# A change to a kernel

A Trainium2 kernel in raw Bass. Each change is traced through the code before it is run; then its result is given, and at the end why.

## The inputs

From the reference program:

~~~python
D_MODEL = 1024
BATCH = 1
SEQ = 512
DEPTH = 1
EPS = 1e-6
A_GROUPS = 8
A_GROUP_DIM = D_MODEL // A_GROUPS
A_WIDTH = A_GROUPS * A_GROUP_DIM
CHUNK = 128
B_HEADS = 8
B_HEAD_DIM = D_MODEL // 16
B_V_DIM = 2 * B_HEAD_DIM
QK_WIDTH = B_HEADS * 2 * B_HEAD_DIM
B_WIDTH = B_HEADS * B_V_DIM
Q_BLOCK = 128
IN_COLS = 2 * A_WIDTH + 2 * QK_WIDTH + B_WIDTH
N_GROUPS = 4
EXPERTS_PER_GROUP = 8
N_EXPERTS = N_GROUPS * EXPERTS_PER_GROUP
TOP_K = 2
D_EXPERT = D_MODEL // 4
MOE_BLOCK = 128
CHUNK_2 = 64
SB_BLOCK = 128
DN_HEADS = 4
DN_DK = 128
DN_DV = 128
DN_CONV = 4
SB_HEADS = 8
SB_DH = 64
DN_WIDTH = DN_HEADS * DN_DV
SB_WIDTH = SB_HEADS * SB_DH
N_BRANCH = 2
A_QKV1 = 2 * DN_HEADS * DN_DK + DN_WIDTH
A_Z1 = A_QKV1 + DN_WIDTH
A_B1 = A_Z1 + DN_HEADS
A_A1 = A_B1 + DN_HEADS
B_QKV1 = A_A1 + 3 * SB_WIDTH
B_Z1 = B_QKV1 + SB_WIDTH
G1 = B_Z1 + N_BRANCH * D_MODEL
PROJ_WIDTH = G1
_drawn_inputs = setup_inputs
def setup_inputs(seed=0):
    out = dict(first_inputs(seed))
    for name, value in second_inputs(seed + 1).items():
        if name != "x":
            out[name + "_2"] = value
    return out
def setup_inputs(seed=0):
    import zlib
    import numpy as np
    out = dict(_drawn_inputs(seed))
    spreads = {}
    factors = {'v_norm_g': 3.841,
     'b_s': 3.051,
     'q_norm_g': 4.395,
     'k_norm_g': 2.943,
     'lambda_k1': 5.281,
     'lambda_q2': 5.657,
     'sub_norm_g': 4.047,
     'b_gate': 3.865,
     'b_rg': 6.009,
     'b_re': 4.889,
     'norm_gain_2': 5.877,
     'b_gate_2': 8.0,
     'dn_out_gain_2': 8.0,
     'sb_q_gain_2': 8.0,
     'sb_k_gain_2': 8.0}
    for name, (base, spread) in spreads.items():
        noise = np.random.default_rng([zlib.crc32(name.encode()), seed]).standard_normal(out[name].shape)
        drawn = base * np.exp(spread * noise) if base else spread * noise
        out[name] = __import__('jax').numpy.asarray(drawn.astype(out[name].dtype))
    for name, factor in factors.items():
        out[name] = (out[name] * factor).astype(out[name].dtype)
    return out
~~~

## The kernel

This version passes the check below. Parts that the changes do not touch are left out, as marked.

~~~python
import collections
from contextlib import ExitStack
import concourse.bass as bass
import concourse.mybir as mybir
F32 = mybir.dt.float32
# ... lines 6 to 11 stand in the diff
MUL, ADD, SUB, MAX, MIN = ALU.mult, ALU.add, ALU.subtract, ALU.max, ALU.min
P = 128
BANKS = 8
BANK = 512
EPS = 1e-6
NEG = -1.0e30
class Signal:
    def __init__(self, sem, step=1):
        self.sem, self.step, self.count, self.at, self.counting = sem, step, 0, {}, True
    def mark(self, *event):
        self.count += self.step
        if event:
            assert self.counting or self.at[event] >= self.count, event
            if self.counting:
                self.at[event] = self.count
        return self.sem, self.step
    def also(self, *event):
        if self.counting:
            self.at[event] = self.count
    def now(self):
        return self.sem, self.count
    def __getitem__(self, event):
        event = event if isinstance(event, tuple) else (event,)
        return self.sem, self.at.get(event, 0) if self.counting else self.at[event]
# ... lines 36 to 38 left out
    def wait_ge(self, sem, value):
        if value > self.past.get(sem.name, 0):
            self.past[sem.name] = value
            self.e.wait_ge(sem, value)
class Counting:
    def matmul(self, *a, **k):
        return self
# ... lines 46 to 54 left out
class Banks:
    def __init__(self):
        self.of = {}
        self.begin()
    def begin(self):
        self.full, self.inside, self.before = collections.deque(range(BANKS)), [None] * BANKS, {}
    def take(self, key):
        b = self.full.popleft()
        self.before[key], self.inside[b], self.of[key] = self.inside[b], key, b
    def filled(self, key):
        self.full.append(self.of[key])
def build(nc, x, norm1_g, w_in, v_norm_g, w_s, b_s, q_norm_g, k_norm_g, lambda_q1, lambda_k1,
# ... lines 67 to 71 left out
    sb = lambda name, shape, dt=F32: ctx.enter_context(nc.sbuf_tensor(name, shape, dt))
    SEQ, D = x.shape[1], x.shape[2]
    NT = SEQ // P
    KD = D // P
    HB = 4
    UNIT = 2048
# ... lines 78 to 81 left out
    NG, NE = w_rg.shape[2], w_re.shape[2]
# ... lines 83 to 85 left out
    CAP = 64
    EXTRA = (SEQ * TOPK) // (CAP + 1)
    PAIRS = NE // 2
# ... lines 89 to 91 left out
    SBH, SBD = 8, sb_q_gain_2.shape[1]
    TAPS = conv_w_2.shape[1]
    LEAD = TAPS - 1
    LEVELS = 6
    NB = 2 * DH
    N16 = NT * DH
    NH = DH * DK
    xn_dram = nc.dram_tensor("xn_scratch", [SEQ, D], F32, kind="Internal").ap()
    gate_dram = nc.dram_tensor("gate_scratch", [KD, P, SEQ], F32, kind="Internal").ap()
    x2_dram = nc.dram_tensor("x2_scratch", [SEQ, D], F32, kind="Internal").ap()
    NR, NS = 3, 2
    raw = sb("raw", [P, NR, UNIT])
    with nc.sbuf_tensor("w_plain", [P, 2 * NS, UNIT], F32) as w_plain:
        pass
    whi = sb("whi", [P, NS, UNIT], F32R)
    wlo = sb("wlo", [P, NS, UNIT], F32R)
    with nc.sbuf_tensor("h_plain", [P, 4, UNIT], F32) as h_plain:
        pass
    hthi = sb("hthi", [P, KD, SEQ], F32R)
    htlo = sb("htlo", [P, KD, SEQ], F32R)
    with nc.sbuf_tensor("y_plain", [P, 2, KD, SEQ], F32) as y_plain:
        pass
    yhi = sb("yhi", [P, KD, SEQ], F32R)
    ylo = sb("ylo", [P, KD, SEQ], F32R)
    m_all = sb("merged", [P, KD * SEQ])
    W = sb("work", [P, 4, UNIT])
    T = sb("scratch", [P, 5632])
    C = sb("consts", [P, 1536])
    SM = sb("smalls", [P, 2360])
    SI = sb("small_ints", [P, 192], I32)
# ... lines 122 to 127 stand in the diff
        return ap.unsqueeze(len(ap.shape)).broadcast_to(shape)
    def as_f32(ap):
        return ap.bitcast(F32)
    def tiles(ap):
        return ap.rearrange("p (i n) -> p i n", i=NT)
    def heads(ap):
        return ap.rearrange("p (h n) -> p h n", h=DH)
# ... lines 135 to 140 left out
    def piece(whole, at, limit, shape):
# ... lines 142 to 144 left out
        a = whole[:, at[0]:at[0] + n]
        at[0] += n
        assert at[0] <= limit, at
# ... lines 148 to 151 left out
    tmp_ = lambda *shape: piece(T, t_at, 5632, shape)
    ident, ones, upper, vcols = const(P), const(P), const(P), const(P)
    level = [const(P) for _ in range(LEVELS)]
# ... lines 155 to 157 left out
    def column(name, ap, n):
        at = v_at[0]
# ... lines 160 to 162 left out
    for name, ap, n in (
# ... lines 164 to 170 left out
        at = column(name, ap, n)
        column_loads.append((vrows[at:at + n, :], ap))
    for name, g in (("q1", q_norm_g), ("k1", k_norm_g), ("q2", sb_q_gain_2), ("k2", sb_k_gain_2)):
        at = column(name, g, 1)
# ... lines 175 to 177 left out
    g1, gv, bg, g2, g3, bg2 = (columns[n] for n in ("g1", "gv", "bg", "g2", "g3", "bg2"))
# ... lines 179 to 314 left out
    pe, ve, ac, po = (Signal(sem(f"{n}_done")) for n in ("tensor", "vector", "scalar", "pool"))
# ... lines 316 to 329 left out
    bank = Banks()
    def inside(*key):
        return PS[:, bank.of[key] if not pe.counting else 0, :]
    def emptied(key):
        done = ("out", *(key or ()))
        return ve[done] if done in ve.at else ac[done] if done in ac.at else (pe.sem, 0)
# ... lines 336 to 377 left out
    osg = T[:, 0:DE]
    oht = T[:, DE:DE + 2 * P].rearrange("p (k n) -> p k n", k=2)
    OVT, OVU, OVD = PS[:, 0:2, :], PS[:, 2, :], PS[:, 4:6, :]
    NAT = tiles(W[:, 0:3, :].rearrange("p a n -> p (a n)"))
    UB = T[:, 1024:1024 + 2 * (SEQ + 4)].rearrange("p (u n) -> p u n", u=2)
    SGB = T[:, 2560:2560 + 2 * SEQ].rearrange("p (u n) -> p u n", u=2)
    CV = W[:, 3, :].rearrange("p (c n) -> p c n", c=HB)
    bat = T[0:NB, 3584:3584 + SEQ]
    ZA = m_all[:, 0:UNIT].rearrange("p (c n) -> p c n", c=HB)
    ZB = m_all[:, UNIT:2 * UNIT].rearrange("p (c n) -> p c n", c=HB)
    places = [T[:, n * BANK:(n + 1) * BANK] for n in range(11)]
# ... lines 389 to 396 left out
    beside_nat = {"qb": raw[:, 1, :], "kb": raw[:, 2, :]}
    PAUSE = 5
    spread = lambda a, i: bc(by_tile(a, i), [P, DH, DK])
    each = lambda a: a.unsqueeze(1).broadcast_to([P, DH, P])
    O = NAT[:, :, 2 * NH:3 * NH]
    sq_out = T[:, 0:UNIT]
    tmp2 = T[:, UNIT:UNIT + 2 * BANK].rearrange("p (u n) -> p u n", u=2)
    SQ2 = T[:, 0:UNIT]
# ... lines 405 to 419 stand in the diff
        def fresh(*key):
            bank.take(key)
            on.wait_ge(*emptied(bank.before[key]))
            return PS[:, bank.of[key], :]
        def turn(o, i):
            n = i.shape[0]
            return e.transpose(o, i, ident[0:n, 0:n])
# ... lines 427 to 430 left out
        def normalise_by_tile(tag):
            on.wait_ge(*po["ident"])
            for k in range(KD):
                bank.take((tag, k))
            for i in range(NT):
                on.wait_ge(*(ve[tag, "xs", i] if i < NT - 1 else ac[tag, "xs", i]))
                for k in range(KD):
                    if i == 0:
                        on.wait_ge(*emptied(bank.before[tag, k]))
                    m = turn(PS[:, bank.of[tag, k], i * P:i * P + P], xs[:, i, k * P:k * P + P])
                    if i == NT - 1:
                        m.then_inc(*pe.mark(tag, k))
                        bank.filled((tag, k))
        def turn_tile(i):
            on.wait_ge(*ve["out", "wo", 1, i])
            for a in range(2):
                ps = fresh("x1t", i, a)
# ... lines 448 to 451 left out
        def router(i):
            of = slice(i * (NG + NE), (i + 1) * (NG + NE))
# ... lines 454 to 463 left out
        def part(name, b, kh, turned, hi, lo, ready=None, by_k=None):
# ... lines 465 to 467 left out
            for c in range(HB):
# ... lines 469 to 472 left out
                for k in range(HB):
# ... lines 474 to 477 left out
                    if kh == 0 and k == 0:
                        on.wait_ge(*emptied(bank.before[key]))
# ... lines 480 to 495 left out
        def product(name, b, turned, hi, lo, ready=None, by_k=None, first=0):
# ... lines 497 to 499 left out
        def natural_in_steps(name, b, ready):
# ... lines 501 to 503 left out
            for c0 in range(0, HB, 2):
                for c in (c0, c0 + 1):
                    bank.take((name, b, c))
                for kh in range(n):
                    for c in (c0, c0 + 1):
                        cols, key = slice(c * P, c * P + P), (name, b, c)
                        wh, wl = parts[kh]
                        for k in range(HB):
# ... lines 512 to 514 left out
                            if kk == 0:
                                on.wait_ge(*emptied(bank.before[key]))
# ... lines 517 to 526 left out
        on.wait_ge(*po["ident"])
        ps = fresh("vectors")
        e.transpose(ps[:, 0:P], vrows[:, :], ident).then_inc(*pe.mark("vectors"))
# ... lines 530 to 653 left out
        ps = fresh("biases")
# ... lines 655 to 658 left out
        for _ in part("wo", 1, 0, False, hthi, htlo, by_k=merged):
# ... lines 660 to 673 left out
        ps = fresh("rank")
# ... lines 675 to 677 left out
        e.matmul(rp, upper, both5, start=True, stop=False, skip_group_check=True)
# ... lines 679 to 683 left out
        ps = fresh("info")
# ... lines 685 to 689 left out
        ps = fresh("info weights")
# ... lines 691 to 703 left out
        def up(m, a):
# ... lines 705 to 711 left out
            for k in range(KD):
                for x in range(2):
                    rows_ = slice(x * CAP, x * CAP + CAP)
# ... lines 715 to 726 left out
        def down(m):
            u, j = m % 2, unit["down", m][0]
            w = [raw_place(j + x).rearrange("p (k n) -> p k n", k=2) for x in range(2)]
            for half in range(2):
# ... lines 731 to 735 left out
                for k in range(2):
                    for x in range(2):
                        rows_ = slice(x * CAP, x * CAP + CAP)
# ... lines 739 to 802 left out
        ps = fresh("ba")
# ... lines 804 to 808 left out
        ps = fresh("dta")
# ... lines 810 to 812 left out
        for _ in part("za", 0, 0, True, hthi, htlo, h_ready):
            pass
        ps = fresh("bat")
# ... lines 816 to 821 left out
        for _ in part("za", 0, 1, True, hthi, htlo, h_ready):
            pass
        ps = fresh("sums")
# ... lines 825 to 836 left out
        for _ in part("zb", 0, 0, True, hthi, htlo, h_ready):
# ... lines 838 to 860 left out
        def turn_weighted(i):
            on.wait_ge(*ve["kb", i])
            turn4(i, "kbT", heads(NAT[:, i, NH:2 * NH]))
        def delta_tile(i):
            kT_, kbT, _, qdT, _, dec, MT, TI, TT, qkT, nwT, GR = sets[i % 2]
# ... lines 866 to 896 left out
            for c in range(2):
                R = slice(64 * c, 64 * c + 64)
# ... lines 899 to 917 left out
                m.then_inc(*pe.mark(("qS", c), i))
# ... lines 919 to 939 left out
        for n, _ in enumerate(part("zb", 0, 1, True, hthi, htlo, h_ready)):
# ... lines 941 to 949 left out
        for _ in beside:
            pass
        def delta_output():
            on.wait_ge(*ve["O"])
            for h in range(DH):
# ... lines 955 to 958 left out
                bank.filled(("ya2", h))
        def product_around(name, b, hi, lo, ready, early):
            j0, n = unit[name, b]
            for c in range(HB):
                bank.take((name, b, c))
            for kh in range(2):
                j = j0 + kh
                wh, wl = halves(j)
                for c in range(HB):
# ... lines 968 to 970 left out
                    if kh == 0:
                        on.wait_ge(*emptied(bank.before[key]))
                    for k in range(HB):
                        kk, cols = kh * HB + k, slice(c * P, c * P + P)
                        m = passes(PS[:, bank.of[key], :], hi[:, kk, cols], lo[:, kk, cols], wh[:, k, :],
                                   wl[:, k, :], kk == 0, kk == KD - 1)
                    if kh:
                        m.then_inc(*pe.mark(*key))
                        bank.filled(key)
                    elif c == HB - 1:
                        m.then_inc(*pe.mark("unit", j))
                if kh == 0:
                    early()
            pe.also("unit", j)
# ... lines 985 to 1042 stand in the diff
            product("u2a", b, True, yhi[:, 0:4, :], ylo[:, 0:4, :], by_k=lambda k: ve["ya2", k])
        for b in range(2):
            product("g2b", b, True, hthi, htlo, h_ready)
        for b in range(2):
            product("u2b", b, True, yhi[:, 4:8, :], ylo[:, 4:8, :], by_k=lambda k: ve["yb2", k])
        for b in range(2):
            product("out", b, False, hthi, htlo, by_k=lambda k: ve["merged2", k])
    def vector(e):
        on = Waits(e)
        tt, ts, stt = e.tensor_tensor, e.tensor_scalar, e.scalar_tensor_tensor
        t_at[0] = TEMPORARIES
        next_unit = [0]
        def settle():
            on.wait_ge(*ve.now())
        def red(o, a, op, neg=False):
            return e.tensor_reduce(o, a, AX_X, op, negate=neg)
        def split():
            j = next_unit[0]
            next_unit[0] += 1
            hi, lo = split_place(j)
            on.wait_ge(*ac["hi", j])
            tt(lo, raw_place(j), as_f32(hi), SUB).then_inc(*ve.mark("lo", j))
        def mean_square(tag, n, count):
            ts(rms_tmp[:, 0:n], stat[tag][0], 1.0 / count, EPS, MUL, ADD).then_inc(*ve.mark("mean", tag))
# ... lines 1067 to 1069 left out
        def inverse_root(tag, n):
            v, _, y, h = (rms_tmp[:, i * 32:i * 32 + n] for i in range(4))
            r = stat[tag][1]
            on.wait_ge(*ac["root", tag])
            stt(h, y, -0.5, y, MUL, MUL).then_inc(*ve.mark())
# ... lines 1075 to 1077 left out
            stt(r, h, 1.5, y, ADD, MUL).then_inc(*ve.mark())
            return r
        def normalise(tag, gains, before=()):
# ... lines 1081 to 1085 left out
            for i in range(NT - 1):
                ts(xs[:, i, :], s[:, i, :], r[:, i:i + 1], None, MUL).then_inc(*ve.mark(tag, "xs", i))
# ... lines 1088 to 1090 left out
            for k in range(KD):
                on.wait_ge(*ac["hi", tag, k])
# ... lines 1093 to 1110 left out
        on.wait_ge(*ac["ba hi"])
        tt(wbal, wba, as_f32(wbah), SUB).then_inc(*ve.mark("ba split"))
        for b in range(2):
# ... lines 1114 to 1126 left out
            for g in range(4):
# ... lines 1128 to 1139 left out
                on.wait_ge(*ac["ya hi", gg])
                tt(ylo[:, gg, :], tmp, as_f32(yhi[:, gg, :]), SUB).then_inc(*ve.mark("ya", gg))
# ... lines 1142 to 1151 left out
        ts(lam3[0:1, :], lam3[0:1, :], -LAM_INIT, None, ADD).then_inc(*ve.mark("lam"))
        def gains_and_distances():
            on.wait_ge(*pe["nlam"])
            e.tensor_copy(nlam, inside("nlam")[:, 0:1]).then_inc(*ve.mark("out", "nlam"))
            ts(sg8, sg, 1.0 - LAM_INIT, None, MUL).then_inc(*ve.mark())
            for n, a in (("q1", gq8["q1"]), ("q2", gq8["q2"])):
                ts(a, columns[n], HD ** -0.5, None, MUL).then_inc(*ve.mark("gains"))
# ... lines 1159 to 1161 left out
        def scores(b, n):
            h, i = steps[n]
            u, w = n % DEEP, P * (i + 1)
            if i == 0:
                on.wait_ge(*po["dist"])
                on.wait_ge(*pe["turned", "k", b, HB - 1])
                settle()
                ts(BI, dist, 2.0 ** (-8.0 * (b * 4 + h + 1) / HEADS1), None, MUL).then_inc(*ve.mark())
# ... lines 1170 to 1177 left out
            red(ring3[:, u, 0:2], S_[:, u, :, 0:w], MAX, neg=True).then_inc(*ve.mark("max", b, n))
# ... lines 1179 to 1434 left out
        for n in range(2):
            of = slice(n * NT, (n + 1) * NT)
# ... lines 1437 to 1575 left out
        for n in range(2):
            part, tag = NAT[:, :, n * NH:(n + 1) * NH], f"len{n}"
# ... lines 1578 to 1604 left out
        def weigh_turned(i):
# ... lines 1606 to 1608 left out
            tt(Kn, Kn, spread(betaf, i), MUL).then_inc(*ve.mark("kb", i))
            tt(Qn, Qn, spread(egc, i), MUL).then_inc(*ve.mark("qd", i))
        def differences(i):
# ... lines 1612 to 1615 left out
            ts(dec, dec, 0.0, None, MIN).then_inc(*ve.mark("dec", i))
        def delta_tile(i):
            kT_, kbT, _, qdT, _, dec, MT, TI, TT, qkT, nwT, GR = sets[i % 2]
# ... lines 1619 to 1625 left out
            tt(BT, MT, each(level[0]), MUL).then_inc(*ve.mark())
            settle()
            tt(TT, each(ident), BT, SUB).then_inc(*ve.mark("TT", i, 0))
            yield
            settle()
            tt(BT, MT, each(level[1]), MUL).then_inc(*ve.mark("BT", i, 1))
# ... lines 1632 to 1635 left out
            for l in range(1, LEVELS):
                if l < LEVELS - 1:
                    on.wait_ge(*pe[("Q", l), i])
                    tt(BT, MT, each(level[l + 1]), MUL).then_inc(*ve.mark("BT", i, l + 1))
# ... lines 1640 to 1657 left out
            for c in range(2):
                R = slice(64 * c, 64 * c + 64)
                on.wait_ge(*pe[("wS", c), i])
                if c:
                    on.wait_ge(*pe[("qS", 0), i])
                elif i:
                    on.wait_ge(*pe[("qS", 1), i - 1])
                settle()
                tt(vn[R], u_[R], heads(inside(("wS", c), i))[R], ADD).then_inc(*ve.mark("out", ("wS", c), i))
# ... lines 1667 to 1669 left out
                on.wait_ge(*pe[("qS", c), i])
# ... lines 1671 to 1688 left out
        def beside_steps():
            for name in ("qb", "kb"):
# ... lines 1691 to 1706 left out
                tt(d, d, bc(r, [P, 32, SBD]), MUL).then_inc(*ve.mark(name, 0, "normed"))
# ... lines 1708 to 1722 left out
        while chains:
            for c in list(chains):
# ... lines 1725 to 1727 left out
        for _ in beside:
# ... lines 1729 to 1739 left out
        for h in range(DH):
            on.wait_ge(*pe["ya2", h])
            if h > 1:
                on.wait_ge(*ve["ya2", h - 2])
            stt(tmp2[:, h % 2, :], inside("ya2", h), dng, ZA[:, h, :], MUL, MUL).then_inc(*ve.mark("out", "ya2", h))
            on.wait_ge(*ac["ya2 hi", h])
            tt(ylo[:, h, :], tmp2[:, h % 2, :], as_f32(yhi[:, h, :]), SUB).then_inc(*ve.mark("ya2", h))
        ve.also("delta out")
        split()
        on.wait_ge(*pe["turned", "kb", 0, HB - 1])
# ... lines 1750 to 1781 stand in the diff
            split()
        for b in range(2):
            split()
            for c in range(HB):
                k = b * HB + c
                on.wait_ge(*pe["u2a", b, c])
                on.wait_ge(*ac["out", "g2a", 1, HB - 1])
# ... lines 1789 to 1794 left out
        for b in range(2):
            for _ in range(2):
                if next_unit[0] < UNITS:
                    split()
            for c in range(HB):
                cols = slice(b * BANK, b * BANK + BANK)
# ... lines 1801 to 1804 left out
    def scalar(e):
        on = Waits(e)
        next_unit, table = [0], [None]
        def settle():
            on.wait_ge(*ac.now())
# ... lines 1810 to 1814 left out
        def act(o, i, f, bias=0.0, scale=1.0, accum_out=None):
            need = {ACT.Exp: LOGS, ACT.Ln: LOGS, ACT.Sigmoid: "sigmoid_and_others"}.get(f)
            if need:
                use(need)
            if accum_out is None:
                return e.activation(o, i, f, bias=bias, scale=scale)
            return e.activation(o, i, f, bias=bias, scale=scale, accum_out=accum_out)
        def split():
            j = next_unit[0]
            next_unit[0] += 1
            hi, _ = split_place(j)
            on.wait_ge(*raw_got[raw_slot[j]][j])
            if split_prior[j] is not None:
                on.wait_ge(*pe["unit", split_prior[j]])
            act(hi, raw_place(j), ACT.Copy).then_inc(*ac.mark("hi", j))
        def root(tag, n):
            v, l, y, _ = (rms_tmp[:, i * 32:i * 32 + n] for i in range(4))
            on.wait_ge(*ve["mean", tag])
            act(l, v, ACT.Ln).then_inc(*ac.mark())
            settle()
            act(y, l, ACT.Exp, scale=-0.5).then_inc(*ac.mark("root", tag))
        def normalise(tag, gains, ready, before=()):
# ... lines 1837 to 1846 left out
            act(xs[:, NT - 1, :], s[:, NT - 1, :], ACT.Copy, scale=stat[tag][1][:, NT - 1:NT]).then_inc(
                *ac.mark(tag, "xs", NT - 1))
            on.wait_ge(*ve["out", "vectors"])
            for k in range(KD):
                on.wait_ge(*pe[tag, k])
                act(hthi[:, k, :], inside(tag, k), ACT.Copy, scale=gains[:, k:k + 1]).then_inc(*ac.mark("hi", tag, k))
        def natural_block(name, b, dst, squares, free=()):
            for c in range(HB):
# ... lines 1855 to 1858 left out
                act(o, inside(name, b, c), ACT.Copy).then_inc(*ac.mark("out", name, b, c))
                if squares is not None:
                    settle()
                    act(tiles(squares)[:, c, :], o, ACT.Square).then_inc(*ac.mark())
# ... lines 1863 to 1870 left out
        act(wbah, wba, ACT.Copy).then_inc(*ac.mark("ba hi"))
        for b in range(2):
# ... lines 1873 to 1879 left out
            for c in range(HB):
# ... lines 1881 to 1883 left out
                act(ut[:, c, :], inside("u", b, c), ACT.Copy).then_inc(*ac.mark("out", "u", b, c))
            for g in range(4):
                gg = b * 4 + g
                on.wait_ge(*ve["gated", gg])
                act(yhi[:, gg, :], spat_tmp[:, g % 2, :], ACT.Copy).then_inc(*ac.mark("ya hi", gg))
        on.wait_ge(*ve["lam sums"])
        act(lam2[0:1, :], lam1[0:1, :], ACT.Exp).then_inc(*ac.mark("lam"))
        def gates(name, bias, c0, ready):
            for b in range(2):
                split()
                split()
                for c in range(HB):
                    k = b * HB + c
                    on.wait_ge(*pe[name, b, c])
                    for r in ready:
                        on.wait_ge(*r)
                    act(gate[:, k, :], inside(name, b, c), ACT.Sigmoid, bias=bias[:, c0 + k:c0 + k + 1]).then_inc(
                        *ac.mark("out", name, b, c))
        def turn_block(tag, b, dst, gain, free):
            d = dst.rearrange("p (c n) -> p c n", c=HB)
            for c in range(HB):
                on.wait_ge(*pe["turned", tag, b, c])
                for f in free:
                    on.wait_ge(*f)
                act(d[:, c, :], inside("turned", tag, b, c), ACT.Copy, scale=gain).then_inc(
                    *ac.mark("out", "turned", tag, b, c))
        def turn_weights(b, n):
# ... lines 1911 to 1915 left out
            act(AT[:, n % 2, 0:w], inside("weights", b, n)[:, 0:w], ACT.Copy).then_inc(
# ... lines 1917 to 1954 left out
        def beside_attention(half):
            for step in range(GATED + KD * 2):
                if step in SPLITS:
                    split()
                at = step % (KD * HB) - HB * HB
# ... lines 1960 to 2137 left out
        act(bat, inside("ba")[0:NB, :], ACT.Copy).then_inc(*ac.mark("out", "ba"))
        split()
        def silu_gate(name, free, blocks=range(HB)):
# ... lines 2141 to 2148 left out
        act(ab, gl, ACT.Abs).then_inc(*ac.mark())
        settle()
        act(ab, ab, ACT.Exp, scale=-1.0).then_inc(*ac.mark())
        settle()
        act(ab, ab, ACT.Ln, bias=1.0).then_inc(*ac.mark())
        act(ea, dta[:, DH:], ACT.Exp).then_inc(*ac.mark("softplus"))
        for n in range(2):
# ... lines 2156 to 2159 left out
            act(tiles(W[:, 3, :]), NAT[:, :, n * NH:(n + 1) * NH], ACT.Square).then_inc(
# ... lines 2161 to 2163 left out
        act(edl, edl, ACT.Exp).then_inc(*ac.mark())
        act(gend, sums[:, 2 * N16:], ACT.Exp).then_inc(*ac.mark())
        act(egc, gc, ACT.Exp).then_inc(*ac.mark("decays"))
        silu_gate("za", lambda c: ve["silu", 10 + c])
        split()
        def turn4(i, name, dst):
            on.wait_ge(*pe[name, i])
            act(dst, heads(inside(name, i)), ACT.Copy).then_inc(*ac.mark("out", name, i))
# ... lines 2172 to 2178 left out
        def weighted(i):
            dec = sets[i % 2][5]
            on.wait_ge(*ve["dec", i])
            act(dec, dec, ACT.Exp).then_inc(*ac.mark("decay", i))
# ... lines 2183 to 2186 left out
        def delta_tile(i):
            kT_, kbT, _, qdT, _, dec, MT, TI, TT, qkT, nwT, GR = sets[i % 2]
            Q = kbT
            Vn = heads(NAT[:, i, 2 * NH:3 * NH])
            on.wait_ge(*(ve["tiles clear"] if i < 2 else ve["finished", i - 2]))
# ... lines 2192 to 2195 left out
            for l in range(1, LEVELS):
# ... lines 2197 to 2199 left out
                act(Q, heads(inside(("Q", l), i)), ACT.Copy).then_inc(*ac.mark("out", ("Q", l), i))
# ... lines 2201 to 2203 left out
            act(nwT, heads(inside("nw", i)), ACT.Copy, scale=-1.0).then_inc(*ac.mark("out", "nw", i))
            yield "state"
            for c in range(2):
                R = slice(64 * c, 64 * c + 64)
# ... lines 2208 to 2213 left out
                on.wait_ge(*pe[("qS", c), i])
                act(Vn[R], heads(inside(("qS", c), i))[R], ACT.Copy).then_inc(*ac.mark("out", ("qS", c), i))
# ... lines 2216 to 2224 left out
        def beside_steps():
            before = None
            for name in ("qb", "kb"):
                dst = tiles(beside_nat[name])
                for c in range(HB):
# ... lines 2230 to 2234 left out
                    if before:
                        on.wait_ge(*ve[before])
                    else:
                        on.wait_ge(*ve["lo", LATE - 2])
                        on.wait_ge(*ve["tiles clear"])
                    before = "sums", name, c
                    act(beside_sq, inside(name, 0, c), ACT.Square).then_inc(*ac.mark("squares", name, c))
                    act(dst[:, c, :], inside(name, 0, c), ACT.Copy).then_inc(*ac.mark("out", name, 0, c))
# ... lines 2243 to 2261 left out
        while chains:
            for c in list(chains):
# ... lines 2264 to 2266 left out
        for _ in beside:
            pass
        settle()
        on.wait_ge(*ve["chains"])
        act(tiles(sq_out), O, ACT.Square).then_inc(*ac.mark("o squares"))
        root("dout", N16)
        for h in range(DH):
            on.wait_ge(*ve["out", "ya2", h])
            act(yhi[:, h, :], tmp2[:, h % 2, :], ACT.Copy).then_inc(*ac.mark("ya2 hi", h))
        natural_block("vb", 0, W[:, 0, :], None, [pe["ya2", DH - 1]])
# ... lines 2277 to 2319 stand in the diff
        for k in range(KD):
            ac.also("merged2", "gate", k)
        merge_second(1, "merged2", pe["g2b", 1, HB - 1])
        split()
        split()
    def gpsimd(e):
        on = Waits(e)
        def settle():
            on.wait_ge(*po.now())
        e.memset(ident, 0.0).then_inc(*po.mark())
        settle()
        e.affine_select(out=ident, in_=ident, compare_op=ALU.not_equal, fill=1.0, base=0, pattern=[[-1, P]],
                        channel_multiplier=1).then_inc(*po.mark("ident"))
# ... lines 2333 to 2335 left out
        e.affine_select(out=upper, in_=ones, compare_op=ALU.is_gt, fill=0.0, base=0, pattern=[[1, P]],
                        channel_multiplier=-1).then_inc(*po.mark("upper"))
# ... lines 2338 to 2343 left out
        e.iota(dist_i, pattern=[[1, BANK]], base=-(SEQ - P), channel_multiplier=-1).then_inc(*po.mark("iota"))
        on.wait_ge(*ve["dist"])
        e.affine_select(out=dist, in_=dist, compare_op=ALU.is_ge, fill=NEG, base=SEQ - P, pattern=[[-1, BANK]],
# ... lines 2347 to 2356 left out
        def gather(m):
# ... lines 2358 to 2361 left out
            e.indirect_dma_start(out=XG[:, m % 2, :], out_offset=None, in_=xn_dram,
                                 in_offset=bass.IndirectOffsetOnAxis(ap=idx[:, m:m + 1], axis=0),
                                 bounds_check=SEQ - 1, oob_is_err=False).then_inc(*xg_got[m % 2].mark(m))
# ... lines 2365 to 2380 left out
        with e.If(v):
# ... lines 2382 to 2385 left out
            for j in range(EXTRA):
                if j:
                    more.wait_ge(*ov_y[j - 1])
                of = idx[:, PAIRS + j:PAIRS + j + 1]
# ... lines 2390 to 2401 left out
    def sync(e):
        on = Waits(e)
        def load(j):
# ... lines 2405 to 2420 left out
            elif prior < LATE <= j and s:
                on.wait_ge(*pe["turned", "kb" if s == 2 else "qb", 0, HB - 1])
# ... lines 2423 to 2426 left out
        for i in range(NT):
            e.dma_start(m_all[:, i * D:(i + 1) * D], xv[:, i, :]).then_inc(*x_got[i].mark(i))
# ... lines 2429 to 2457 left out
        on.wait_ge(*ve["merged", "sum", KD - 1])
# ... lines 2459 to 2475 left out
                    e.dma_start(dst, src[0, bass.ds(expert, 1)].rearrange("o (p k) f -> (o p) k f", k=k)).then_inc(
                        *ov_w.mark(j))
            more.wait_ge(*ov_y[EXTRA - 1])
        on.wait_ge(*yo_put[PAIRS - 1])
        on.wait_ge(*x1_put["all"])
        for i in range(NT):
            e.dma_start(x1[:, i, :], x2_dram[i * P:i * P + P, :]).then_inc(*x2_tile[i].mark(i))
# ... lines 2483 to 2490 stand in the diff
                cols = slice(b * BANK, b * BANK + BANK)
                on.wait_ge(*ve["result", b, c])
                e.dma_start(out[0, c * P:c * P + P, cols], xw[:, c, cols]).then_inc(*out_put.mark())
        on.wait_ge(*out_put.now())
    programs = tensor, vector, scalar, gpsimd, sync
    for program in programs:
        program(Counting())
# ... lines 2498 to 2500 left out
    with nc.Block() as block:
        @block.sync
        def _(e):
            sync(e)
        @block.tensor
        def _(e):
            tensor(e)
        @block.vector
        def _(e):
            vector(e)
        @block.scalar
        def _(e):
            scalar(e)
        @block.gpsimd
        def _(e):
# ... lines 2516 to 2522 left out
def kernel(**inputs):
# ... lines 2524 to 2528 left out
    for name in INPUTS:
        a = np.ascontiguousarray(inputs[name])
        arrays[f"in_{name}"] = a
        args.append(nc.dram_tensor(f"in_{name}", a.shape, mybir.dt.from_np(a.dtype),
                                   kind="ExternalInput").ap())
    shape = inputs["x"].shape
    args.append(nc.dram_tensor("result", shape, F32, kind="ExternalOutput").ap())
# ... lines 2536 to 2538 left out
~~~

## The check

Each version is built for the chip and then run in the instruction-level simulator with its race detector on. The run must end, and the outputs must be finite and agree with the reference within bounds. A version can fail by a data race, a semaphore race, a deadlock, NaN or inf, wrong values, a read of memory that it has not written, or a refusal by the build. The simulator fills memory that was never written with NaN and refuses most reads of bytes that still belong to an earlier tile.

## Change 1, to the kernel above

~~~diff
--- before.py
+++ after.py
@@ -6,6 +6,7 @@
 F32R = mybir.dt.float32r
 I32 = mybir.dt.int32
 U32 = mybir.dt.uint32
+BF16 = mybir.dt.bfloat16
 ALU = mybir.AluOpType
 ACT = mybir.ActivationFunctionType
 AX_X = mybir.AxisListType.X
@@ -122,6 +123,7 @@
     SX = sb("extra_tiles", [P, NE], I32)
     wba_r = sb("wba_r", [P, 2, KD * 2 * DH], F32R)
     vrows = sb("vector_rows", [P, P])
+    mask = sb("mask", [P, 2, P], BF16)
     idx = sb("slot_tokens", [P, COLS], U32)
     PS = ctx.enter_context(nc.psum_tensor("PS", [P, BANKS, BANK], F32))
     def bc(ap, shape):
@@ -405,15 +407,20 @@
     qS = W[:, 1, :].rearrange("p (c n) -> p c n", c=HB)
     kS = W[:, 2, :].rearrange("p (c n) -> p c n", c=HB)
     vS = tiles(W[:, 0, :])
-    tri, nones, negm = level[0], level[1], level[2]
+    tri, nones = level[0], level[1]
     widths = [SEQ - P * j for j in range(NT)]
-    offs = [sum(widths[:j]) for j in range(NT)]
-    SPW = sum(widths)
-    SP_ = T[:, 0:2 * SPW].rearrange("p (u n) -> p u n", u=2)
-    A_ = T[:, 2 * SPW:4 * SPW].rearrange("p (u n) -> p u n", u=2)
-    L_ = W[:, 3, :].rearrange("p (u n) -> p u n", u=4)
-    OUT_ = T[:, 4 * SPW:4 * SPW + BANK]
-    backward = list(reversed(range(NT)))
+    offs = {3: 0, 2: P, 1: 3 * P, 0: 6 * P}
+    rounds = [((3, 2), 0, 3 * P), ((1,), 3 * P, 3 * P), ((0,), 6 * P, 4 * P)]
+    sticks = [(pair, *r) for pair in range(SBH // 2) for r in rounds]
+    STICKS, RING, STEEP = len(sticks), 3, 17.0
+    SP_ = T[:, 0:4 * 10 * P].rearrange("p (b u n) -> p b u n", b=2, u=2)
+    shares = [W[:, 3, 8 * P:14 * P], m_all[:, 0:6 * P], m_all[:, 6 * P:12 * P], W[:, 3, 0:8 * P]]
+    shares = [a.rearrange("p (u n) -> p u n", u=2) for a in shares]
+    shares_of = lambda s: shares[s // 3 % 2 if s % 3 == 0 else 1 + s % 3]
+    OUT_ = T[:, 40 * P:40 * P + BANK]
+    stick_banks = lambda s: PS[:, 2 * (s % RING):2 * (s % RING) + 2, :]
+    out_bank = lambda pair: 2 * RING + pair % 2
+    before = dict.fromkeys(range(BANKS))
     TEMPORARIES = t_at[0]
     def tensor(e):
         on = Waits(e)
@@ -985,58 +992,76 @@
         product_around("vb", 0, hthi, htlo, h_ready, delta_output)
         for name in ("qb", "kb"):
             turn_block(name, 0, beside_nat[name], ve[name, 0, "normed"])
-        def stick_scores(h, j):
-            R = slice(64 * (h % 2), 64 * (h % 2) + 64)
-            ps = fresh("stick", h, j)
+        for n in range(BANKS):
+            bank.take(("claimed", n))
+            before[bank.of["claimed", n]] = bank.before["claimed", n]
+        def stick_scores(s):
+            pair, blocks, at, w = sticks[s]
+            z = stick_banks(s)
+            if len(blocks) > 1:
+                on.wait_ge(*ve["cleared", pair])
+            elif s < RING:
+                for u in range(2):
+                    on.wait_ge(*emptied(before[2 * s + u]))
+            else:
+                on.wait_ge(*ac["out", "stick", s - RING])
             on.wait_ge(*ac["out", "turned", "qb", 0, HB - 1])
             on.wait_ge(*ac["out", "turned", "kb", 0, HB - 1])
-            e.matmul(ps[:, 0:widths[j]], kS[R, h // 2, j * P:j * P + P], qS[R, h // 2, j * P:SEQ], start=True, stop=True,
-                     skip_group_check=True).then_inc(*pe.mark("stick", h, j))
-        def stick_weights(h, j):
-            u, ps = h % 2, PS[:, bank.of["stick", h, j], :]
-            on.wait_ge(*ve["keep", h, j])
+            for j in blocks:
+                o = offs[j] - at
+                for u in range(2):
+                    R = slice(64 * u, 64 * u + 64)
+                    m = e.matmul(z[:, u, o:o + widths[j]], kS[R, pair, j * P:j * P + P], qS[R, pair, j * P:SEQ],
+                                 start=len(blocks) == 1, stop=False, skip_group_check=True)
             on.wait_ge(*ve["tri"])
-            e.matmul(ps[:, 0:P], ident, negm, start=False, stop=False, skip_group_check=True)
-            for j2 in range(j, NT):
-                m = e.matmul(ps[:, (j2 - j) * P:widths[j]], tri if j2 == j else nones,
-                             SP_[:, u, offs[j2]:offs[j2] + widths[j2]], start=False, stop=j2 == NT - 1,
-                             skip_group_check=True)
-            m.then_inc(*pe.mark("rest", h, j))
-            bank.filled(("stick", h, j))
-        def stick_values(h):
-            u, pair = h % 2, h // 2
-            if u == 0:
-                fresh("stick out", pair)
-            o3 = tiles(PS[:, bank.of["stick out", pair], :])
-            on.wait_ge(*ac["out", "stick", h, 0])
+            for j in blocks:
+                o = offs[j] - at
+                for u in range(2):
+                    m = e.matmul(z[:, u, o:o + P], mask[:, 0, :], mask[:, 1, :], start=False, stop=True, skip_group_check=True)
+            m.then_inc(*pe.mark("stick", s))
+        def stick_rest(s):
+            pair, blocks, at, w = sticks[s]
+            z = stick_banks(s)
+            on.wait_ge(*ve["keep", s])
+            for j in blocks:
+                o = offs[j] - at
+                for j2 in range(j, NT):
+                    for u in range(2):
+                        m = e.matmul(z[:, u, o + (j2 - j) * P:o + widths[j]], tri if j2 == j else nones,
+                                     SP_[:, pair % 2, u, offs[j2]:offs[j2] + widths[j2]], start=False, stop=j2 == NT - 1,
+                                     skip_group_check=True)
+            m.then_inc(*pe.mark("rest", s))
+        def stick_values(pair):
+            b = out_bank(pair)
+            on.wait_ge(*(emptied(before[b]) if pair < 2 else ve["out", "stick out", pair - 2]))
             on.wait_ge(*ac["out", "vb", 0, HB - 1])
-            for i in range(NT):
-                for j in range(i + 1):
-                    lo_ = offs[j] + (i - j) * P
-                    m = e.matmul(o3[:, i, 64 * u:64 * u + 64], A_[:, u, lo_:lo_ + P], vS[:, j, h * SBD:(h + 1) * SBD],
-                                 start=j == 0, stop=j == i)
-            m.then_inc(*pe.mark("stick values", h))
-            if u:
-                bank.filled(("stick out", pair))
-        def stick_out(pair):
-            ps = fresh("yb2", pair)
-            on.wait_ge(*ac["out", "stick out", pair])
-            for i in range(NT):
-                m = turn(ps[:, i * P:i * P + P], OUT_[:, i * P:i * P + P])
-            m.then_inc(*pe.mark("yb2", pair))
-            bank.filled(("yb2", pair))
-        for j in backward:
-            stick_scores(0, j)
-        for h in range(SBH + 1):
-            for j in backward:
-                if h < SBH:
-                    stick_weights(h, j)
-                if h + 1 < SBH:
-                    stick_scores(h + 1, j)
-                if j == NT - 2 and h:
-                    stick_values(h - 1)
-                if j == 0 and h and h % 2 == 0:
-                    stick_out((h - 1) // 2)
+            for s in (3 * pair + 2, 3 * pair + 1, 3 * pair):
+                _, blocks, at, w = sticks[s]
+                on.wait_ge(*ac["out", "stick", s])
+                for j in reversed(blocks):
+                    o = offs[j] - at
+                    for u in range(2):
+                        h, rows_ = 2 * pair + u, slice(SBD * u, SBD * u + SBD)
+                        m = e.matmul(PS[rows_, b, j * P:SEQ], vS[:, j, h * SBD:(h + 1) * SBD],
+                                     shares_of(s)[:, u, o:o + widths[j]], start=j == 0, stop=j == NT - 1,
+                                     skip_group_check=True)
+            m.then_inc(*pe.mark("stick values", pair))
+        stick_scores(0)
+        stick_scores(1)
+        for s in range(STICKS):
+            stick_rest(s)
+            if s + 2 < STICKS:
+                stick_scores(s + 2)
+            if s and s % 3 == 0:
+                stick_values(s // 3 - 1)
+        stick_values(SBH // 2 - 1)
+        for s in range(STICKS - RING, STICKS):
+            for u in range(2):
+                bank.inside[2 * (s % RING) + u] = "stick", s
+                bank.full.append(2 * (s % RING) + u)
+        for pair in (SBH // 2 - 2, SBH // 2 - 1):
+            bank.inside[out_bank(pair)] = "stick out", pair
+            bank.full.append(out_bank(pair))
         for b in range(2):
             product("g2a", b, True, hthi, htlo, h_ready)
         for b in range(2):
@@ -1750,32 +1775,54 @@
         settle()
         tt(tri, upper, ones, SUB).then_inc(*ve.mark())
         settle()
-        ts(negm, tri, -NEG, None, MUL).then_inc(*ve.mark())
+        ts(mask[:, 1, :], tri, -NEG, None, MUL).then_inc(*ve.mark())
+        e.tensor_copy(mask[:, 0, :], ident).then_inc(*ve.mark())
         ts(nones, ones, -1.0, None, MUL).then_inc(*ve.mark("tri"))
-        split()
-        def stick_softplus(h, j):
-            u, w = h % 2, widths[j]
-            li = h * NT + NT - 1 - j
-            s_ = SP_[:, u, offs[j]:offs[j] + w]
-            on.wait_ge(*ac["softplus", h, j])
-            if h > 1:
-                on.wait_ge(*pe["rest", h - 2, 0])
-            stt(s_, inside("stick", h, j)[:, 0:w], 0.0, L_[:, li % 4, 0:w], MAX, ADD).then_inc(*ve.mark("l", li))
-            settle()
-            tt(s_[:, 0:P], s_[:, 0:P], upper, MUL).then_inc(*ve.mark("keep", h, j))
+        def stick_held(s):
+            pair, blocks, at, w = sticks[s]
+            on.wait_ge(*pe["stick", s])
+            if pair > 1:
+                on.wait_ge(*pe["rest", 3 * pair - 4])
+            ts(SP_[:, pair % 2, :, at:at + w], stick_banks(s)[:, :, 0:w], STEEP, None, MIN).then_inc(
+                *ve.mark("held", s))
+        def stick_softplus(s):
+            pair, blocks, at, w = sticks[s]
+            sp = SP_[:, pair % 2, :, at:at + w]
+            on.wait_ge(*ac["log part", s])
+            tt(sp, stick_banks(s)[:, :, 0:w], sp, MAX).then_inc(*ve.mark("keep", s))
         def stick_out(pair):
-            on.wait_ge(*pe["yb2", pair])
-            tt(OUT_, inside("yb2", pair), ZB[:, pair, :], MUL).then_inc(*ve.mark("out", "yb2", pair))
+            on.wait_ge(*pe["stick values", pair])
+            if pair:
+                on.wait_ge(*ac["yb2 hi", pair - 1])
+                settle()
+            tt(OUT_, PS[:, out_bank(pair), :], ZB[:, pair, :], MUL).then_inc(*ve.mark("out", "stick out", pair))
+        def stick_low(pair):
             on.wait_ge(*ac["yb2 hi", pair])
             tt(ylo[:, 4 + pair, :], OUT_, as_f32(yhi[:, 4 + pair, :]), SUB).then_inc(*ve.mark("yb2", pair))
-        for j in backward:
-            stick_softplus(0, j)
-        for h in range(SBH + 1):
-            for j in backward:
-                if h + 1 < SBH:
-                    stick_softplus(h + 1, j)
-                if j == 0 and h and h % 2 == 0:
-                    stick_out((h - 1) // 2)
+        def stick_clear(pair):
+            if pair:
+                on.wait_ge(*ac["out", "stick", 3 * pair - 3])
+            else:
+                for u in range(2):
+                    on.wait_ge(*emptied(before[u]))
+            e.memset(stick_banks(0)[:, :, 0:3 * P], 0.0).then_inc(*ve.mark("cleared", pair))
+        stick_clear(0)
+        stick_held(0)
+        stick_held(1)
+        for s in range(STICKS):
+            stick_softplus(s)
+            if s > 4 and s % 3 == 2:
+                stick_low(s // 3 - 1)
+            if 0 < s < STICKS - 1:
+                stick_held(s + 1)
+            if s == 1:
+                split()
+            if s % 3 == 1 and s // 3 + 1 < SBH // 2:
+                stick_clear(s // 3 + 1)
+            if s > 3 and s % 3 == 1:
+                stick_out(s // 3 - 1)
+        stick_out(SBH // 2 - 1)
+        stick_low(SBH // 2 - 1)
         ve.also("stick end")
         for b in range(2):
             split()
@@ -2277,43 +2324,34 @@
         turn_block("qb", 0, W[:, 1, :], gq8["q2"], [pe["ya2", DH - 1]])
         split()
         turn_block("kb", 0, W[:, 2, :], columns["k2"], [pe["ya2", DH - 1]])
-        split()
-        def stick_softplus(h, j):
-            w, li = widths[j], h * NT + NT - 1 - j
-            l = L_[:, li % 4, 0:w]
-            on.wait_ge(*pe["stick", h, j])
-            on.wait_ge(*(ve["l", li - 4] if li > 3 else pe["turned", "kb", 0, HB - 1]))
-            act(l, inside("stick", h, j)[:, 0:w], ACT.Abs).then_inc(*ac.mark())
-            settle()
-            act(l, l, ACT.Exp, scale=-1.0).then_inc(*ac.mark())
-            settle()
-            act(l, l, ACT.Ln, bias=1.0).then_inc(*ac.mark("softplus", h, j))
-        def stick_weights(h, j):
-            u, w = h % 2, widths[j]
-            on.wait_ge(*pe["rest", h, j])
-            if h > 1:
-                on.wait_ge(*pe["stick values", h - 2])
-            act(A_[:, u, offs[j]:offs[j] + w], inside("stick", h, j)[:, 0:w], ACT.Exp).then_inc(
-                *ac.mark("out", "stick", h, j))
-        for j in backward:
-            stick_softplus(0, j)
-        for h in range(SBH + 1):
-            for j in backward:
-                if h < SBH:
-                    stick_weights(h, j)
-                if h + 1 < SBH:
-                    stick_softplus(h + 1, j)
-                if j == NT - 2 and h and (h - 1) % 2:
-                    pair = (h - 1) // 2
-                    on.wait_ge(*pe["stick values", h - 1])
-                    if pair:
-                        on.wait_ge(*ve["yb2", pair - 1])
-                    act(OUT_, inside("stick out", pair), ACT.Copy).then_inc(*ac.mark("out", "stick out", pair))
-                if j == 0 and h and h % 2 == 0:
-                    pair = (h - 1) // 2
-                    on.wait_ge(*ve["out", "yb2", pair])
-                    act(yhi[:, 4 + pair, :], OUT_, ACT.Copy).then_inc(*ac.mark("yb2 hi", pair))
-        gates("g2a", bg2, 0, [pe["stick values", SBH - 1], pe["yb2", 3]])
+        def stick_log(s):
+            pair, blocks, at, w = sticks[s]
+            sp = SP_[:, pair % 2, :, at:at + w]
+            on.wait_ge(*ve["held", s])
+            act(sp, sp, ACT.Exp).then_inc(*ac.mark())
+            settle()
+            act(sp, sp, ACT.Ln, bias=1.0).then_inc(*ac.mark("log part", s))
+        def stick_shares(s):
+            pair, blocks, at, w = sticks[s]
+            on.wait_ge(*pe["rest", s])
+            if s // 3 >= (2 if s % 3 == 0 else 1):
+                on.wait_ge(*pe["stick values", s // 3 - (2 if s % 3 == 0 else 1)])
+            act(shares_of(s)[:, :, 0:w], stick_banks(s)[:, :, 0:w], ACT.Exp).then_inc(*ac.mark("out", "stick", s))
+        def stick_high(pair):
+            on.wait_ge(*ve["out", "stick out", pair])
+            act(yhi[:, 4 + pair, :], OUT_, ACT.Copy).then_inc(*ac.mark("yb2 hi", pair))
+        stick_log(0)
+        stick_log(1)
+        for s in range(STICKS):
+            stick_shares(s)
+            if s + 2 < STICKS:
+                stick_log(s + 2)
+            if s == 0:
+                split()
+            if s > 3 and s % 3 == 1:
+                stick_high(s // 3 - 1)
+        stick_high(SBH // 2 - 1)
+        gates("g2a", bg2, 0, [pe["stick values", SBH // 2 - 1]])
         for b in range(2):
             split()
         gates("g2b", bg2, KD, [ve["first merged"]])
@@ -2483,8 +2521,7 @@
         on.wait_ge(*x2_tile[NT - 1][NT - 1])
         for j in range(TWO + NR, UNITS):
             load(j)
-        on.wait_ge(*pe["yb2", 3])
-        on.wait_ge(*pe["stick values", SBH - 1])
+        on.wait_ge(*pe["stick values", SBH // 2 - 1])
         e.dma_start(xw, x2_dram.rearrange("(i p) d -> p i d", p=P)).then_inc(*x2_got.mark("all"))
         for b in range(2):
             for c in range(HB):
~~~

### Trace

1. The hunks in order.
 - `BF16` is added. SBUF tensor `mask` is [P, 2, P] bf16, 512 B per partition.
 - Layout: `offs` is {3:0, 2:128, 1:384, 0:768}. There are three `rounds` per head pair, and `sticks` has 12 entries. `SP_` is T[0:5120], `OUT_` is T[5120:5632]. `shares` lie in W[:, 3] and m_all. Sticks use PSUM banks 0-5 and outputs use banks 6-7.
 - Tensor: `stick_scores`, `stick_rest` and `stick_values` are rewritten, the eight banks are claimed and given back, and the PE transpose "yb2" is removed.
 - Vector: `mask` is written, `stick_held`, `stick_softplus`, `stick_out`, `stick_low` and `stick_clear` appear, and `split()` moves to s == 1.
 - Scalar: `stick_log`, `stick_shares` and `stick_high` appear, `split()` moves to s == 0, and `gates("g2a")` waits on values of pair 3.
 - Sync: the wait for `xw` is now `pe["stick values", 3]` alone.

2. Space. The printed tensors give raw 24576, whi+wlo 32768, hthi+htlo 32768, yhi+ylo 32768, merged 16384, work 32768, scratch 22528, consts 6144, smalls 9440, ints 768, SX 128 (NE = 32), wba_r 512, vrows 512 and mask 512. The sum is 212576 B. `idx` has COLS columns, a hidden number. At least 31 are needed by `idx[:, PAIRS + j:...]`, with 16 pairs and 15 extras, which is 124 B. The total is 212700 B, against about 212,800 B, so about 100 B remain. The printed sum fits; hidden allocations cannot be added.

3. Layout arithmetic. Widths are 512, 384, 256, 128. Blocks 3 and 2 fill 0:384, block 1 fills 384:768 and block 0 fills 768:1280. Each pair and head has 10*128 = 1280 columns, so 2*2*1280 = 5120, and `OUT_` ends at 5632, the width of T. Shares of 768 columns give 384 per head; W[:, 3, 0:1024] gives 512 for block 0. `shares_of` picks index 0 or 1 for s%3 == 0, 2 for s%3 == 1 and 3 for s%3 == 2. The sizes agree.

4. Could two score groups in one bank clear each other's written bits? For blocks (3, 2), `start=len(blocks) == 1` is False, and `e.memset(stick_banks(0)[:, :, 0:3 * P], 0.0)` precedes them. The Trainium skill's PSUM page says that zero plus no `first_mm` gives the same answer whether bits are set or clear. Columns 0:128 and 128:384 are disjoint and all zeroed. s%3 == 0 always maps to banks 0 and 1, so clearing `stick_banks(0)` hits the right pair.

5. Mask values. `tri` is -1 where column <= partition, so `mask[:, 1]` is -1e30 there. Held gives -1e30, Exp gives 0, Ln(1) gives 0, and max(-1e30, 0) is 0, which replaces the multiply by `upper`. For z above 17, max takes z. Values are finite and match softplus. `settle()` stands between `tri` and its reader, and the "tri" mark follows both mask writes.

6. `stick_values`. Block j = 0 comes first (s = 3*pair+2), covers 0:512 and carries start=True on rows 64u:64u+64. The two heads therefore clear separate quadrants. Blocks 1, 2, 3 then accumulate on 128:512, 256:512, 384:512. The result is head dimension by token, the layout the old transpose produced for `ZB[:, pair, :]`. The removed transpose needs nothing in its place.

7. Bank bookkeeping. Eight `bank.take` calls need eight entries in `full`; the lines proving that all are there are partly left out. At the end banks 0-5 get ("stick", 9..11) and banks 6, 7 get ("stick out", 2..3). `emptied` finds `ac["out", "stick", s]` and `ve["out", "stick out", pair]`, both marked.

8. Start of the handshake, per queue.
 - PE: scores 0, scores 1, rest 0, scores 2, rest 1, scores 3...
 - Vector: clear 0, held 0, held 1, softplus 0, softplus 1, held 2, split, clear 1.
 - Scalar: log 0, log 1, shares 0, log 2, split.
 
 Scores 0 needs clear 0. Held 0 and 1 need scores 0 and 1. Rest 0 needs softplus 0, which needs log 0. Log 2 needs held 2, which stands before the vector's split. The vector's split needs the scalar's split, reached after log 2. Clear 1 needs shares 0. All are met.

9. Middle trips, s = 2 and 3. Vector: softplus 2, held 3, then softplus 3, held 4. Scalar: shares 1, log 3, then shares 2, log 4, then shares 3, log 5. PE: rest 2, scores 4, then rest 3, scores 5, values 0. Scores 5 waits on shares 2 and held 4 on scores 4. Nothing is circular here, since each log(s+2) waits for a held issued with no dependency on later scalar work.

10. Trip s = 4. Vector: softplus 4, held 5, clear 2 (waits `ac["out","stick",3]`), then `stick_out(0)`, which waits `pe["stick values", 0]`, issued in PE's trip 3. Scalar: shares 4, then `if s + 2 < STICKS: stick_log(s + 2)`, that is log 6, and only after it `stick_high(0)`. Log 6 begins with `on.wait_ge(*ve["held", s])` for 6. Where is held 6 issued? `if 0 < s < STICKS - 1: stick_held(s + 1)` issues it in the vector's trip 5.

11. Vector trip 5 in code order: `stick_softplus(5)`, then `if s > 4 and s % 3 == 2: stick_low(s // 3 - 1)`, that is `stick_low(0)`, and then `stick_held(6)`. `stick_low(0)` begins `on.wait_ge(*ac["yb2 hi", pair])`. That event is marked only in `stick_high(0)`, which stands behind log 6 on the scalar queue. So the vector waits for the scalar's high 0, the scalar waits in front of it for held 6, and held 6 stands behind the vector's wait.

12. Could `Waits` drop one of these waits? It skips only a value already passed. On the vector, the last `ac` value waited for is log part 5, and "yb2 hi" 0 is counted after log part 6. On the scalar, held 6 is counted after keep 5. Neither is skipped. No other engine increments these semaphores: `ac` and `ve` marks are attached only to their own engine's instructions in the printed code. The cycle does not depend on timing.

13. Remaining places. The first writes into W[:, 3] and the ZA part of m_all follow `pe["rest", s]`, which follows vector work issued after ZA's last read. SP_ reuse for pair 2 waits `pe["rest", 2]`, since 3*2-4 = 2, the last reader of pair 0. Score rows 0-63 and 64-127 write different banks. No race is found before trip 5.

14. Weighing. The cycle held 6 → low 0 → high 0 → log 6 → held 6 is met on every schedule, before any output. The space margin and the hidden bank queue are only possible earlier refusals. The forecast is a hang between VectorE and ScalarE in the fifth and sixth stick trips.

Verdict before the run: it deadlocks (chance of passing: 3 in 100).

### Result

The version deadlocked.

~~~text
DeadlockException: Deadlock detected!
simulate(): machine quiescent with 59 timeline(s) still parked — deadlock:
  core 0 I-11037: parked on SemWait { wait: SyncWait { sync_type: semaphore, id: 101, ant_name: Some("vector_done"), wait_mode: sem_ge_imm, wait_value: Some(973), wait_reg: None }, receive_overhead_ns: 8 }
  core 0 I-11516: parked on SemWait { wait: SyncWait { sync_type: semaphore, id: 96, ant_name: Some("barrier_Pool_Activation_PE_DVE_SP_gather"), wait_mode: sem_ge_imm, wait_value: Some(4), wait_reg: None }, receive_overhead_ns: 8 }
  core 0 I-626: parked on SemWait { wait: SyncWait { sync_type: semaphore, id: 101, ant_name: Some("vector_done"), wait_mode: sem_ge_imm, wait_value: Some(992), wait_reg: None }, receive_overhead_ns: 0 }
[cut]
~~~

## Trying a fix

Steps 10 to 12 found this cycle. The waiter on `vector_done` 973 is likely log 6 awaiting held 6; counting printed marks onward makes 992 the next split's. The message is cut. With the scalar's order kept, held 6 must precede low 0; exchanging the vector calls also cures trip 8.

~~~diff
--- before.py
+++ after.py
@@ -1812,8 +1812,8 @@
         for s in range(STICKS):
             stick_softplus(s)
+            if 0 < s < STICKS - 1:
+                stick_held(s + 1)
             if s > 4 and s % 3 == 2:
                 stick_low(s // 3 - 1)
-            if 0 < s < STICKS - 1:
-                stick_held(s + 1)
             if s == 1:
                 split()
~~~

Held 6 then needs only scores 6 and rest 2, so log 6 and high 0 can run and low 0 follows; held 9 does the same in trip 8. Held writes `SP_`, low reads `OUT_`, so they share no bytes, and `stick_out(1)` still settles after low 0. Mark totals and space stay equal. The remaining risk is a race or wrong values in later sticks or left-out lines, which the hang hid. Chance of passing: 77 in 100.

The patched version passed the check.

The run confirms that the exchange removes the hang and that no race or wrong value lay behind it; the patched version was not run on a chip. It cures the fault by order alone: no wait is added or dropped, and the rewrite stays whole. It gives up only the earlier place of `stick_low`. The same exchange covers trips 5 and 8; in trip 11 no held follows, so no other printed place needs mending.

## Why change 1 failed

A wait on an in-order queue holds back all that is issued behind it, so the event it waits for must not need any of that. The Trainium skill calls the ScalarE and VectorE queues strict FIFO and lists unsatisfiable semaphore waits as a cause of hangs, so a chip would hang too (not run).

Before the change, ScalarE's `stick_softplus` waited for `pe["stick", h, j]` and `ve["l", li - 4]`, a mark four blocks back, and VectorE had no held stage to issue first.

The trace in hindsight. The forecast of the trace was right. Step 11 decided it, with step 10 supplying the ScalarE order and step 12 showing that `Waits` drops neither wait. The margin of step 2 and the bank queue of step 7 rested on left-out lines; the build was not refused, and the patched version passed with both unchanged. The passing run supports step 13's finding of no race, in the simulator.

To carry over. When software-pipelined stages on two in-order engines hand work back and forth, write both queues out in code order for each trip where a further stage joins, and check that no wait stands in front of an instruction that the awaited event itself needs, directly or through the other queue. This rests on the printed code and on the strict FIFO queues of ScalarE and VectorE.
